# A change to a kernel

A Trainium2 kernel in Tile. Each change is traced through the code before it is run; then its result is given, and at the end why.

## The inputs

From the reference program:

~~~python
D_MODEL = 1024
BATCH = 1
SEQ = 1024
DEPTH = 2
N_MIXERS = 2
N_POOL_LAYERS = (DEPTH + 1) // 2
N_GDN_LAYERS = DEPTH // 2
PLE_DIM = 256
D_FF = 4 * D_MODEL
POOL_WINDOWS = (2, 4, 8, 16)
N_POOL_GROUPS = len(POOL_WINDOWS)
POOL_GROUP = D_MODEL // N_POOL_GROUPS
GDN_HEADS = 8
GDN_HEAD_DIM = 128
GDN_KEY_DIM = GDN_HEADS * GDN_HEAD_DIM
GDN_VAL_DIM = GDN_HEADS * GDN_HEAD_DIM
GDN_CONV_DIM = 2 * GDN_KEY_DIM + GDN_VAL_DIM
GDN_IN_DIM = GDN_CONV_DIM + GDN_VAL_DIM + 2 * GDN_HEADS
CONV_WIDTH = 4
CHUNK = 64
DEEPNORM_ALPHA = (2.0 * DEPTH) ** 0.25
DEEPNORM_BETA = (8.0 * DEPTH) ** -0.25
LN_EPS = 1e-5
RMS_EPS = 1e-6
L2_EPS = 1e-6
kernel_name = "pool_gdn_deepnorm_hybrid"
_drawn_inputs = setup_inputs
def setup_inputs(seed: int = 0) -> dict:
    key = jax.random.key(seed)
    ks = jax.random.split(key, 20)
    f32 = jnp.float32
    nrm = lambda k, s: jax.random.normal(k, s, f32)
    dt = jnp.exp(jax.random.uniform(ks[9], (N_GDN_LAYERS, GDN_HEADS), f32,
                                    math.log(1e-3), math.log(1e-1)))
    return {
        "x": nrm(ks[0], (BATCH, SEQ, D_MODEL)),
        "p": nrm(ks[1], (DEPTH, BATCH, SEQ, PLE_DIM)),
        "ln_gain": 1.0 + 0.02 * nrm(ks[2], (DEPTH, 2, D_MODEL)),
        "ln_bias": 0.02 * nrm(ks[3], (DEPTH, 2, D_MODEL)),
        "pool_w": nrm(ks[4], (N_POOL_LAYERS, N_POOL_GROUPS, POOL_GROUP, POOL_GROUP)) * (POOL_GROUP ** -0.5) * DEEPNORM_BETA,
        "pool_b": 0.02 * nrm(ks[5], (N_POOL_LAYERS, N_POOL_GROUPS, POOL_GROUP)),
        "pool_scale": 1.0 + 0.1 * nrm(ks[6], (N_POOL_LAYERS, D_MODEL)),
        "gdn_w_in": nrm(ks[7], (N_GDN_LAYERS, D_MODEL, GDN_IN_DIM)) * (D_MODEL ** -0.5),
        "gdn_conv": nrm(ks[8], (N_GDN_LAYERS, CONV_WIDTH, GDN_CONV_DIM)) * (CONV_WIDTH ** -0.5),
        "gdn_a_log": jnp.log(jax.random.uniform(ks[10], (N_GDN_LAYERS, GDN_HEADS), f32, 1.0, 16.0)),
        "gdn_dt_bias": dt + jnp.log(-jnp.expm1(-dt)),
        "gdn_norm_w": 1.0 + 0.02 * nrm(ks[11], (N_GDN_LAYERS, GDN_HEAD_DIM)),
        "gdn_w_out": nrm(ks[12], (N_GDN_LAYERS, GDN_VAL_DIM, D_MODEL)) * (GDN_VAL_DIM ** -0.5) * DEEPNORM_BETA,
        "mlp_w1": nrm(ks[13], (DEPTH, D_MODEL, D_FF)) * (D_MODEL ** -0.5),
        "mlp_w2": nrm(ks[14], (DEPTH, D_FF, D_MODEL)) * (D_FF ** -0.5) * DEEPNORM_BETA,
        "ple_gate_w": nrm(ks[15], (DEPTH, D_MODEL, D_MODEL)) * (D_MODEL ** -0.5),
        "ple_gate_b": 0.02 * nrm(ks[16], (DEPTH, D_MODEL)),
        "ple_proj": nrm(ks[17], (DEPTH, PLE_DIM, D_MODEL)) * (PLE_DIM ** -0.5),
    }
def setup_inputs(seed=0):
    import zlib
    import numpy as np
    out = dict(_drawn_inputs(seed))
    spreads = {}
    factors = {'pool_b': 3.969, 'gdn_a_log': 2.749, 'gdn_norm_w': 8.0, 'ple_gate_b': 8.0}
    for name, (base, spread) in spreads.items():
        noise = np.random.default_rng([zlib.crc32(name.encode()), seed]).standard_normal(out[name].shape)
        drawn = base * np.exp(spread * noise) if base else spread * noise
        out[name] = __import__('jax').numpy.asarray(drawn.astype(out[name].dtype))
    for name, factor in factors.items():
        out[name] = (out[name] * factor).astype(out[name].dtype)
    return out
~~~

## The kernel

This version passes the check below. Parts that the changes do not touch are left out, as marked.

~~~python
from contextlib import ExitStack
import concourse.bass as bass
import concourse.tile as tile
from concourse import mybir
from concourse._compat import with_exitstack
F32 = mybir.dt.float32
F32R = mybir.dt.float32r
BF16 = mybir.dt.bfloat16
I32 = mybir.dt.int32
AF = mybir.ActivationFunctionType
ALU = mybir.AluOpType
AX = mybir.AxisListType
P = 128
S = 1024
D = 1024
H = 8
WINDOWS = (2, 4, 8, 16)
ALPHA = 4.0 ** 0.25
LN_EPS = 1e-5
RMS_EPS = 1e-6
L2_EPS = 1e-6
RSQRT_SEED = 1597463007.0
ROW_GATE_B = 8
ROW_POOL_B = 10
ROW_POOL_S = 11
@with_exitstack
def trunk(ctx: ExitStack, tc: tile.TileContext, io: dict):
    nc = tc.nc
    V, A, G, T = nc.vector, nc.scalar, nc.gpsimd, nc.tensor
    const = ctx.enter_context(tc.tile_pool(name="const", bufs=1))
    big = ctx.enter_context(tc.tile_pool(name="big", bufs=10))
    wsm = ctx.enter_context(tc.tile_pool(name="wsm", bufs=2))
    rawp = ctx.enter_context(tc.tile_pool(name="rawp", bufs=3))
    tmp = ctx.enter_context(tc.tile_pool(name="tmp", bufs=6))
    psum = ctx.enter_context(tc.tile_pool(name="psum", bufs=8, space=bass.MemoryType.PSUM))
    dram = ctx.enter_context(tc.tile_pool(name="dram", bufs=1, space=bass.MemoryType.DRAM))
    uid = [0]
    def nm(s):
        uid[0] += 1
        return f"{s}_{uid[0]}"
    def new_big(dt, s):
        return big.tile([P, 4096], dt, tag="big", name=nm(s))
    def new_ps():
        return psum.tile([P, 512], F32, tag="ps", name=nm("ps"))
    def new_tmp(dt=F32, s="tmp"):
        return tmp.tile([P, 512], dt, tag="tmp", name=nm(s))
    def new_raw():
        return rawp.tile([P, 1024], F32, tag="raw", name=nm("raw"))
    h4 = lambda ap: ap.rearrange("p (h c) -> p h c", h=4)
    ps4 = lambda: h4(new_ps())
    def split(hi, lo, src):
        A.copy(hi, src)
        V.tensor_tensor(lo, src, hi.bitcast(F32), ALU.subtract)
    def mm3(ps, lh, ll, rh, rl, first, last):
        T.matmul(ps, lh, rh, start=first, stop=False)
        T.matmul(ps, lh, rl, start=False, stop=False)
        T.matmul(ps, ll, rh, start=False, stop=last)
    def load_wsm(src):
        raw = new_raw()
        nc.sync.dma_start(raw, src)
        wh = wsm.tile([P, 8, P], F32R, tag="wh", name=nm("wh"))
        wl = wsm.tile([P, 8, P], F32R, tag="wl", name=nm("wl"))
        split(wh, wl, raw.rearrange("p (k c) -> p k c", k=8))
        return wh, wl
    def load_bc(pool, row):
        t = pool.tile([P, D], F32, tag="bc", name=nm("bc"))
        nc.sync.dma_start(t, io["rows"][row].partition_broadcast(P))
        return t
    def rsqrt(y, v, t):
        V.tensor_scalar(y.bitcast(I32), v.bitcast(I32), -0.5, RSQRT_SEED, ALU.mult, ALU.add)
        for _ in range(3):
            V.tensor_tensor(t, y, y, ALU.mult)
            V.scalar_tensor_tensor(t, t, -0.5, v, ALU.mult, ALU.mult)
            V.scalar_tensor_tensor(y, t, 1.5, y, ALU.add, ALU.mult)
    def new_stats():
        st = const.tile([P, 8, 16], F32, tag="lnsm", name=nm("lnsm"), bufs=2)
        return lambda t: st[:, t, :]
    def layer_norm(y, sm, g, b):
        nmu, ss, v, hv, r, t = (sm[:, i:i + 1] for i in range(2, 8))
        V.tensor_scalar(nmu, sm[:, 0:1], sm[:, 1:2], -1.0 / D, ALU.add, ALU.mult)
        junk = tmp.tile([P, D], BF16, tag="tmp", name=nm("junk"))
        A.activation(junk, y, AF.Square, bias=nmu, accum_out=ss)
        V.scalar_tensor_tensor(y, y, nmu, g, ALU.add, ALU.mult)
        V.tensor_scalar(v, ss, 1.0 / D, LN_EPS, ALU.mult, ALU.add)
        V.tensor_scalar(hv, v, -0.5, None, ALU.mult)
        V.tensor_scalar(r.bitcast(I32), v.bitcast(I32), -0.5, RSQRT_SEED, ALU.mult, ALU.add)
        for _ in range(3):
            V.scalar_tensor_tensor(t, r, hv, r, ALU.mult, ALU.mult)
            V.scalar_tensor_tensor(r, t, 1.5, r, ALU.add, ALU.mult)
        V.scalar_tensor_tensor(y, y, r, b, ALU.mult, ALU.add)
    def transpose_split(y, x, t):
        xh, xl, o = x[0][t // 4], x[1][t // 4], (t % 4) * P
        pss = [ps4() for _ in range(2)]
        for q in range(2):
            for j in range(4):
                k = 4 * q + j
                T.transpose(pss[q][:, j, :], y[:, k * P:(k + 1) * P], ident)
        dst = [(z[:, 4 * q:4 * q + 4, o:o + P]) for z in (xh, xl) for q in range(2)]
        for q in range(2):
            A.copy(dst[q], pss[q])
        for q in range(2):
            V.tensor_tensor(dst[2 + q], pss[q], dst[q].bitcast(F32), ALU.subtract)
    def new_acc():
        a = [new_big(F32, "acc").rearrange("p (t c) -> p t c", t=4) for _ in range(2)]
        return lambda t: a[t // 4][:, t % 4, :]
    def new_xT():
        k8 = lambda s: new_big(F32R, s).rearrange("p (k c) -> p k c", k=8)
        return [k8("xh"), k8("xh")], [k8("xl"), k8("xl")]
    def new_wk():
        k8 = lambda s: new_big(F32R, s).rearrange("p (k c) -> p k c", k=8)
        return k8("wkh"), k8("wkl")
    def load_w_half(wk, src, nh):
        for kk in range(4):
            raw = new_raw().rearrange("p (k c) -> p k c", k=2)
            nc.sync.dma_start(
                raw, src[kk * 256:(kk + 1) * 256, nh * 512:(nh + 1) * 512].rearrange("(k p) c -> p k c", p=P))
            split(wk[0][:, 2 * kk:2 * kk + 2, :], wk[1][:, 2 * kk:2 * kk + 2, :], raw)
    def load_pe(i):
        out = []
        for src in (io["pT"][i], io["ple"][i]):
            dst = new_big(F32R, "pe").rearrange("p (z k c) -> p z k c", z=2, k=2)
            for k in range(2):
                raw = new_raw()
                nc.sync.dma_start(raw, src[k * P:(k + 1) * P, :])
                split(dst[:, 0, k, :], dst[:, 1, k, :], raw)
            out.append(dst)
        return out
    def cols(nh):
        return slice(nh * 512, (nh + 1) * 512)
    def gate_logits(x, wk, gb, t, nh):
        xh, xl, o = x[0][t // 4], x[1][t // 4], (t % 4) * P
        pg = new_ps()
        for k in range(8):
            mm3(pg, xh[:, k, o:o + P], xl[:, k, o:o + P], wk[0][:, k, :], wk[1][:, k, :], k == 0, k == 7)
        s = new_tmp()
        V.tensor_tensor(s, pg, gb[:, cols(nh)], ALU.add)
        A.activation(s, s, AF.Sigmoid)
        return s
    def gate_apply(pe, acc, s, t, nh):
        pT, pw = pe
        pp = new_ps()
        for k in range(2):
            mm3(pp, pT[:, 0, k, t * P:(t + 1) * P], pT[:, 1, k, t * P:(t + 1) * P],
                pw[:, 0, k, cols(nh)], pw[:, 1, k, cols(nh)], k == 0, k == 1)
        V.tensor_tensor(s, s, pp, ALU.mult)
        a = acc(t)[:, cols(nh)]
        V.scalar_tensor_tensor(a, a, ALPHA, s, ALU.mult, ALU.add)
    def gate(i, x, acc, wk, gb, early, pending):
        done = dict(early)
        pe = []
# ... lines 151 to 164 left out
        for t in range(8):
            s = gate_logits(x, wk, gb, t, 1)
            gate_apply(pe, acc, s, t, 1)
    def mlp(i, x, acc, g2, b2, finish, lag):
        xh, xl = x
        stats = new_stats()
        left = []
# ... lines 172 to 205 left out
    x2_d = dram.tile([S, D], F32, name="x2_d")
    sz_d = dram.tile([H, P, S], F32, name="sz_d")
    dt_d = dram.tile([8, 2, P, 512], F32, name="dt_d")
    ad_d = dram.tile([2, H, 8, 64, 64], F32, name="ad_d")
    a21_d = dram.tile([H, 8, 64, 64], F32, name="a21_d")
    t_d = dram.tile([H, 8, 64, 64], F32, name="t_d")
    xd_d = dram.tile([2, H, 8, 64, 64], F32, name="xd_d")
    raw = new_raw()
    nc.sync.dma_start(raw[:, 0:P], io["cmats"][:, 0, :])
    identr = const.tile([P, P], F32R, name="identr")
    V.tensor_copy(identr, raw[:, 0:P])
    ident = identr.bitcast(F32)
    def layer0(pool):
# ... lines 219 to 229 left out
        band = pool.tile([P, 8, P], F32R, tag="band", name="band", bufs=1)
# ... lines 231 to 238 left out
        pbr = pool.tile([P, D], F32, tag="bc", name="pbr")
# ... lines 240 to 243 left out
        bias = pool.tile([P, D], F32R, tag="bc", name="bias")
# ... lines 245 to 248 left out
        ones2 = const.tile([P, P], F32R, tag="ones2", name="ones2")
        V.tensor_copy(ones2, raw[:, 0:P])
        acc = new_acc()
        x1 = new_xT()
        wk = new_wk()
        stats = new_stats()
        early = []
        g1 = b1 = gb = None
        for step in range(11):
# ... lines 258 to 281 left out
            if t < 8:
# ... lines 283 to 287 left out
                for nh in range(2):
                    ps = new_ps()
                    for gg in range(2):
                        g = 2 * nh + gg
                        for k in range(2):
                            mm3(ps[:, gg * 256:(gg + 1) * 256], xh[:, 2 * g + k, :], xl[:, 2 * g + k, :],
                                pwt[:, 0, g, k, :], pwt[:, 1, g, k, :], k == 0, k == 1)
                    split(zh[:, cols(nh)], zl[:, cols(nh)], ps)
            if step == 3:
                load_w_half(wk, io["gate"][0], 0)
                gb = load_bc(pool, ROW_GATE_B)
            t = step - 3
            if 0 <= t < 8:
                transpose_split(acc(t), x1, t)
            t = step - 5
            if 0 <= t < 4:
                early.append((t, gate_logits(x1, wk, gb, t, 0)))
        g2, b2 = load_bc(pool, 1), load_bc(pool, 5)
        gate(0, x1, acc, wk, gb, early, [])
        x2 = new_xT()
        def finish(t):
            nc.sync.dma_start(x2_d[t * P:(t + 1) * P, :], acc(t))
            transpose_split(acc(t), x2, t)
        return x2, mlp(0, x1, acc, g2, b2, finish, 2)
    with tc.tile_pool(name="l0", bufs=4) as pool:
        x2, left = layer0(pool)
    def sm(pool, s, dt=F32):
        return pool.tile([P, 64], dt, tag=s, name=nm(s))
    def bc4(ap):
        return ap.unsqueeze(2).broadcast_to([P, 4, P])
    def chunk(tiles, n, h):
        return tiles[n // 4][:, h, (n % 4) * P:(n % 4 + 1) * P]
    def project(gd, pool, x2, left):
        xh, xl = x2
        raw = new_raw().rearrange("p (a c) -> p a c", a=8)[:, 0:5, :]
        nc.sync.dma_start(raw, io["cmats"][:, 1:6, :])
        cr = pool.tile([P, 5, P], F32R, name="cr")
        V.tensor_copy(cr, raw)
        um, lm, ones = (cr[:, a].bitcast(F32) for a in range(3))
        umr, negr = cr[:, 0], cr[:, 3]
        cw = pool.tile([P, 24, 4], F32, name="cw")
        nc.sync.dma_start(cw, io["conv"])
        nw = pool.tile([P, 1], F32, name="nw")
        nc.sync.dma_start(nw, io["norm_w"])
        hr = pool.tile([P, 2, 64], F32, name="hr")
        nc.sync.dma_start(hr, io["hrow"].partition_broadcast(P))
        halo = pool.tile([P, 24, 3], F32, name="halo")
        ba = pool.tile([64, S], F32, tag="u", name="ba")
        g = {}
        for s in ("beta", "ea", "g", "gl", "kn", "rk", "rt", "ca", "qn"):
            g[s] = sm(pool, s)
        for s in ("bvs", "nc1", "rs", "rs2"):
            g[s] = sm(gd, s)
        ghr = sm(pool, "gh", F32R)
        ex = gd.tile([P, 3, 64], F32, name="ex")
        eg = ex[:, 0, :]
        v3 = lambda t: t.rearrange("p (n h) -> p n h", n=8)
        def gates():
            pst = new_ps().rearrange("p (n c) -> p n c", n=8)
            for n in range(8):
                T.transpose(pst[:, n, :], ba[:, n * P:(n + 1) * P], ident[0:64, 0:64])
            z, e, s1, s2, q = (g[s] for s in ("kn", "rk", "rt", "ca", "qn"))
            beta, ea = g["beta"], g["ea"]
            V.tensor_tensor(v3(z), pst[:, :, 0:8], v3(hr[:, 1, :]), ALU.add)
            V.tensor_scalar(v3(beta), pst[:, :, 32:40], -1.0, 80.0, ALU.mult, ALU.min)
            V.scalar_tensor_tensor(e, z, -1.0, z, ALU.mult, ALU.min)
            A.activation(e, e, AF.Exp)
            A.activation(beta, beta, AF.Exp)
            A.activation(ea, hr[:, 0, :], AF.Exp)
            V.tensor_scalar(s1, e, 2.0, None, ALU.add)
            V.reciprocal(s1, s1)
            V.tensor_tensor(s1, s1, e, ALU.mult)
            V.tensor_tensor(s2, s1, s1, ALU.mult)
            V.tensor_scalar(q, s2, 1.0 / 17.0, None, ALU.mult)
            for c in (15, 13, 11, 9, 7, 5, 3):
                V.scalar_tensor_tensor(q, q, 1.0 / c, s2, ALU.add, ALU.mult)
            V.scalar_tensor_tensor(q, q, 1.0, s1, ALU.add, ALU.mult)
            V.tensor_scalar(z, z, 0.0, None, ALU.max)
            V.scalar_tensor_tensor(z, q, 2.0, z, ALU.mult, ALU.add)
            V.scalar_tensor_tensor(g["g"], ea, -1.0, z, ALU.mult, ALU.mult)
            V.tensor_copy(ghr, g["g"])
            V.tensor_tensor(g["gl"], g["g"], ghr.bitcast(F32), ALU.subtract)
            V.tensor_scalar(beta, beta, 1.0, None, ALU.add)
            V.reciprocal(beta, beta)
        def sums():
            psx = new_ps()[:, 0:192].rearrange("p (a c) -> p a c", a=3)
            for a, m in enumerate((um, lm, ones)):
                T.matmul(psx[:, a, :], m, g["g"], start=True, stop=True)
            A.activation(ex, psx, AF.Exp)
        dec = [new_big(F32, "dec").rearrange("p (n c) -> p n c", n=8) for _ in range(2)]
        masked = {}
        def decay_rhs(gi, n):
            rh, rl = new_tmp(F32R, "dh"), new_tmp(F32R, "dl")
            c = n * 8 + gi * 4
            m4 = lm.unsqueeze(1).broadcast_to([P, 4, P])
            V.tensor_tensor(h4(rh), m4, bc4(ghr.bitcast(F32)[:, c:c + 4]), ALU.mult)
            V.tensor_tensor(h4(rl), m4, bc4(g["gl"][:, c:c + 4]), ALU.mult)
            masked[gi, n] = rh, rl
        def decay(gi, n):
            rh, rl = masked.pop((gi, n))
            ps = new_ps()
            T.matmul(ps, umr, rh, start=True, stop=False)
            T.matmul(ps, umr, rl, start=False, stop=False)
            T.matmul(h4(ps), identr, negr.unsqueeze(1).broadcast_to([P, 4, P]), start=False, stop=True)
            A.activation(dec[gi][:, n, :], ps, AF.Exp)
        def decay_t(gi, n):
            ps = ps4()
            for j in range(4):
                T.transpose(ps[:, j, :], dec[gi][:, n, j * P:(j + 1) * P], ident)
            s = new_tmp()
            A.copy(h4(s), ps)
            nc.sync.dma_start(dt_d[n, gi], s)
        def norm2(tiles, out, h, half):
            ps = ps4()
            for j in range(4):
                T.transpose(ps[:, j, :], chunk(tiles, half * 4 + j, h), ident)
            s = h4(new_tmp())
            if out is g["kn"]:
                A.activation(s, ps, AF.Square)
                V.tensor_reduce(v3(out)[:, half * 4:half * 4 + 4, h], s, AX.X, ALU.add)
                return
            for j in range(4):
                c = (half * 4 + j) * 8 + h
                A.activation(s[:, j, :], ps[:, j, :], AF.Square, accum_out=out[:, c:c + 1])
        def scales(gi):
            c = slice(gi * 4, gi * 4 + 4)
            kn, rk, rt, ca, beta, bvs, nc1 = (v3(g[s])[:, :, c] for s in ("kn", "rk", "rt", "ca", "beta", "bvs", "nc1"))
            V.tensor_scalar(kn, kn, L2_EPS, None, ALU.add)
            rsqrt(rk, kn, rt)
            V.tensor_tensor(bvs, beta, rk, ALU.mult)
            V.scalar_tensor_tensor(ca, bvs, -1.0, rk, ALU.mult, ALU.mult)
            V.tensor_tensor(nc1, ca, v3(eg)[:, :, c], ALU.mult)
        def couple(gi, n):
            ps = ps4()
            at = h4(new_tmp(F32, "at"))
            for j in range(4):
                kc = chunk(K, n, gi * 4 + j)
                T.matmul(ps[:, j, :], kc, kc, start=True, stop=True)
            for j in range(4):
                c = n * 8 + gi * 4 + j
                V.scalar_tensor_tensor(at[:, j, :], ps[:, j, :], g["ca"][:, c:c + 1],
                                       dec[gi][:, n, j * P:(j + 1) * P], ALU.mult, ALU.mult)
            hs = slice(gi * 4, gi * 4 + 4)
            for b in range(2):
                r = slice(b * 64, b * 64 + 64)
                nc.sync.dma_start(ad_d[b, hs, n].rearrange("h i j -> i h j"), at[r, :, r])
            nc.sync.dma_start(a21_d[hs, n].rearrange("h i j -> i h j"), at[64:128, :, 0:64])
        lanes = {}
        def lanes_load():
            L = new_big(F32, "L").rearrange("p (i j) -> p i j", i=64)
            nc.sync.dma_start(L, ad_d.rearrange("b h n i j -> (b h n) i j"))
            lanes["L"] = L
        def substitute(m):
            L = lanes["L"]
            u = pool.tile([P, 1024], F32, tag="u", name=nm("u"))
            mid = (m + 65) // 2
            parts, o = [], 0
            for a, b in ((m + 1, mid), (mid, 64)):
                if b > a:
                    n = (b - a) * m
                    parts.append((a, b, u[:, o:o + n].rearrange("p (i j) -> p i j", j=m)))
                    o += n
            for a, b, v in parts:
                shape = [P, b - a, m]
                V.tensor_tensor(v, L[:, a:b, m:m + 1].broadcast_to(shape), L[:, m:m + 1, 0:m].broadcast_to(shape), ALU.mult)
            for a, b, v in parts:
                V.tensor_tensor(L[:, a:b, 0:m], L[:, a:b, 0:m], v, ALU.add)
        def lanes_store():
            L = lanes["L"]
            V.memset(L.rearrange("p i j -> p (i j)")[:, 0:4096:65], 1.0)
            nc.sync.dma_start(t_d.rearrange("h n i j -> (h n) i j"), L[0:64])
            lt = new_big(F32, "Lt").rearrange("p (i j) -> p i j", i=64)
            A.copy(lt, L.rearrange("p i j -> p j i"))
            nc.sync.dma_start(xd_d.rearrange("b h n i j -> (b h n) i j"), lt)
        def q_scales():
            qn, rs, rs2 = g["qn"], g["rs"], g["rs2"]
            V.tensor_scalar(qn, qn, L2_EPS, None, ALU.add)
            rsqrt(rs, qn, g["rt"])
            V.tensor_scalar(rs, rs, 128.0 ** -0.5, None, ALU.mult)
            V.tensor_tensor(rs2, rs, rs, ALU.mult)
            V.tensor_scalar(rs2, rs2, 1.0 / 128.0, None, ALU.mult)
        heads = {}
        def head_tile(s, hf):
            if (s, hf) not in heads:
                heads[s, hf] = new_big(F32, s).rearrange("p (h c) -> p h c", h=8)
            return heads[s, hf]
        def conv_a(s, h, j, hf, ps):
            xin = pool.tile([P, 516], F32, tag="xin", name=nm("xin"), bufs=2)
            y = head_tile(s, hf)[:, h, :]
            if hf:
                G.tensor_copy(xin[:, 0:3], halo[:, j, :])
            else:
                G.memset(xin[:, 0:3], 0.0)
            A.copy(xin[:, 3:515], ps)
# ... lines 482 to 484 left out
            for c in (2, 1, 0):
                V.scalar_tensor_tensor(y, xin[:, c:c + 512], cw[:, j, c:c + 1], y, ALU.mult, ALU.add)
            return lambda: A.activation(y, y, AF.Silu)
        def z_out(h, hf, ps):
            sg = new_tmp()
            A.activation(sg, ps, AF.Silu)
            A.activation(sg, sg, AF.Copy, scale=nw[:, 0:1])
            nc.sync.dma_start(sz_d[h, :, cols(hf)], sg)
        units = [("ba", 0, 0), ("K", 0, 0), ("ba", 0, 1), ("K", 0, 1)]
        units += [("K", h, hf) for h in range(1, 8) for hf in range(2)]
# ... lines 495 to 498 left out
        side = {}
        def at(u, f, *a):
            side.setdefault(u, []).append(lambda: f(*a))
        for k, f in enumerate(left):
            at(k, f)
        at(3, gates)
        at(5, sums)
        todo = [(gi, n) for gi in range(2) for n in range(8)]
        for k, (gi, n) in enumerate(todo):
            u = 5 + k // 2 * 2
            at(u, decay_rhs, gi, n)
            at(u + 1, decay, gi, n)
            at(u + 2 + k % 2, decay_t, gi, n)
        K = [head_tile("K", 0), head_tile("K", 1)]
        for k in range(16):
            at(4 + k, lambda k=k: norm2(K, g["kn"], k // 2, k % 2))
        at(12, scales, 0)
        at(20, scales, 1)
        for k, (gi, n) in enumerate(todo):
            at(14 + k if gi == 0 else 21 + (k - 8) // 2, couple, gi, n)
        at(25, lanes_load)
        m = 1
        for u in range(27, 51):
            for _ in range(2 if u < 33 else 3):
                if m < 63:
                    at(u, substitute, m)
                    m += 1
        assert m == 63
        at(50, lanes_store)
        for k in range(16):
            at(36 + k, lambda k=k: norm2([heads["Q", 0], heads["Q", 1]], g["qn"], k // 2, k % 2))
        w = {}
        def weights(k):
            if k < len(units):
                s, h, hf = units[k]
                key = (s, h) if s != "V" else (s, h, hf)
                if key not in w:
                    w[key] = load_wsm(io["w_in"][jof[s] + h])
                return w[key]
        fin = None
        for u, (s, h, hf) in enumerate(units):
            wh, wl = weights(u)
            weights(u + 1)
            ps = new_ps()
            for k in range(8):
                mm3(ps, wh[:, k, :], wl[:, k, :], xh[hf][:, k, :], xl[hf][:, k, :], k == 0, k == 7)
            fin = None
            if s == "ba":
                A.copy(ba[:, cols(hf)], ps[0:64, :])
            elif s == "z":
                z_out(h, hf, ps)
            else:
                fin = conv_a(s, h, jof[s] + h, hf, ps)
            for f in side.get(u, []):
                f()
            if fin:
                fin()
        q_scales()
        return heads, g, ex
    def chain(gd, pool, heads, g, ex):
        K, Q, VV = ([heads[s, 0], heads[s, 1]] for s in "KQV")
        eg, esuf, etot = ex[:, 0, :], ex[:, 1, :], ex[:, 2, :]
        St = pool.tile([P, 8, P], F32, tag="S", name="St")
        oT = []
        ctrs, pre = {}, {}
        groups = ((0, range(0, 4)), (1, range(4, 8)))
        g4 = lambda gi: slice(gi * 4, gi * 4 + 4)
        def load(n):
            X = wsm.tile([P, 8, P], F32, tag="wh", name=nm("X"))
            szt = wsm.tile([P, 8, P], F32, tag="wl", name=nm("szt"))
            G.memset(X[64:128, :, 0:64], 0.0)
            nc.sync.dma_start(X[0:64, :, 0:64], xd_d[0, :, n].rearrange("h i j -> i h j"))
            nc.sync.dma_start(X[64:128, :, 64:128], xd_d[1, :, n].rearrange("h i j -> i h j"))
            TA = pool.tile([P, 8, 64], F32, tag="TA", name=nm("TA"), bufs=2)
            nc.sync.dma_start(TA[0:64], t_d[:, n].rearrange("h i j -> i h j"))
            nc.sync.dma_start(TA[64:128], a21_d[:, n].rearrange("h i j -> i h j"))
            nc.sync.dma_start(szt, sz_d[:, :, n * P:(n + 1) * P].rearrange("h d t -> d h t"))
            dts = []
            for gi in range(2):
                dt = pool.tile([P, 512], F32, tag="dt", name=nm("dt"), bufs=4)
                nc.sync.dma_start(dt, dt_d[n, gi])
                dts.append(h4(dt))
            ctr = new_big(F32, "ctr").rearrange("p (a h c) -> p a h c", a=8, h=4)
            pre[n] = dict(X=X, szt=szt, TA=TA, dt=dts, c=ctr, wt={}, qkd={})
        def merge_a(n, gi):
            d = pre[n]
            pw = ps4()
            for j, h in enumerate(groups[gi][1]):
                T.matmul(pw[0:64, j, :], d["TA"][64:128, h, :], d["X"][64:128, h, :], start=True, stop=True)
            wt = h4(new_tmp(F32, "wt"))
            A.copy(wt[0:64], pw[0:64])
            d["wt"][gi] = wt
        def merge_b(n, gi):
            d = pre[n]
            px = ps4()
            for j, h in enumerate(groups[gi][1]):
                T.matmul(px[0:64, j, :], d["TA"][0:64, h, :], d["wt"][gi][0:64, j, :], start=True, stop=True)
            A.copy(d["X"][0:64, g4(gi), 64:128], px[0:64, :, 64:128])
        def kq(n, gi):
            d = pre[n]
            pq = ps4()
            for j, h in enumerate(groups[gi][1]):
                T.matmul(pq[:, j, :], chunk(K, n, h), chunk(Q, n, h), start=True, stop=True)
            V.tensor_tensor(d["dt"][gi], pq, d["dt"][gi], ALU.mult)
        def kv(n, gi):
            d = pre[n]
            c0 = n * 8 + gi * 4
            pk, pv = ps4(), ps4()
            for j, h in enumerate(groups[gi][1]):
                T.transpose(pk[:, j, :], chunk(K, n, h), ident)
            for j, h in enumerate(groups[gi][1]):
                T.transpose(pv[:, j, :], chunk(VV, n, h), ident)
            V.tensor_tensor(d["c"][:, gi], pk, bc4(esuf[:, c0:c0 + 4]), ALU.mult)
            V.tensor_tensor(d["c"][:, 2 + gi], pv, bc4(g["bvs"][:, c0:c0 + 4]), ALU.mult)
        def state_in(n, gi):
            if not n:
                return
            d, c0 = pre[n], n * 8 + gi * 4
            pk, pq = ps4(), ps4()
            for j, h in enumerate(groups[gi][1]):
                T.matmul(pk[:, j, :], chunk(K, n, h), St[:, h, :], start=True, stop=True)
            rp = d["c"][:, 2 + gi]
            for j in range(4):
                V.scalar_tensor_tensor(rp[:, j], pk[:, j], g["nc1"][:, c0 + j:c0 + j + 1], rp[:, j], ALU.mult, ALU.add)
            for j, h in enumerate(groups[gi][1]):
                T.matmul(pq[:, j, :], chunk(Q, n, h), St[:, h, :], start=True, stop=True)
            V.tensor_tensor(d["c"][:, 6 + gi], pq, bc4(eg[:, c0:c0 + 4]), ALU.mult)
        def solve(n, gi):
            d = pre[n]
            pv = ps4()
            for j, h in enumerate(groups[gi][1]):
                T.matmul(pv[:, j, :], d["X"][:, h, :], d["c"][:, 2 + gi, j], start=True, stop=True)
            A.copy(d["c"][:, 4 + gi], pv)
        def state_out(n, gi):
            if n == 7:
                return
            d, c0 = pre[n], n * 8 + gi * 4
            pS = ps4()
            for j, h in enumerate(groups[gi][1]):
                T.matmul(pS[:, j, :], d["c"][:, gi, j], d["c"][:, 4 + gi, j], start=True, stop=True)
            if not n:
                A.copy(St[:, g4(gi), :], pS)
                return
            for j, h in enumerate(groups[gi][1]):
                V.scalar_tensor_tensor(St[:, h, :], St[:, h, :], etot[:, c0 + j:c0 + j + 1], pS[:, j],
                                       ALU.mult, ALU.add)
        def output(n, gi):
            d = pre[n]
            po = ps4()
            o = d["c"][:, 6 + gi]
            for j in range(4):
                T.matmul(po[:, j, :], d["dt"][gi][:, j, :], d["c"][:, 4 + gi, j], start=True, stop=True)
            if n:
                V.tensor_tensor(o, o, po, ALU.add)
            else:
                A.copy(o, po)
        def norm(n):
            d = pre[n]
            f = pool.tile([P, 32], F32, tag="f", name=nm("f"), bufs=2)
            ss, ms, r, t = (f[:, 8 * a:8 * a + 8] for a in range(4))
            for gi in range(2):
                sq = h4(new_tmp(F32, "sq"))
                A.activation(sq, d["c"][:, 6 + gi], AF.Square)
                V.tensor_reduce(ss[:, g4(gi)], sq, AX.X, ALU.add)
            c = slice(n * 8, n * 8 + 8)
            V.tensor_tensor(ms, ss, g["rs2"][:, c], ALU.mult)
            V.tensor_scalar(ms, ms, RMS_EPS, None, ALU.add)
            rsqrt(r, ms, t)
            V.tensor_tensor(r, r, g["rs"][:, c], ALU.mult)
            for gi in range(2):
                o = d["c"][:, 6 + gi]
                for j in range(4):
                    A.activation(o[:, j], o[:, j], AF.Copy, scale=r[:, gi * 4 + j:gi * 4 + j + 1])
        def turn(n, gi):
            d = pre[n]
            if gi == 0 and n % 4 == 0:
                oT.append(new_big(F32, "oT").rearrange("p (h c) -> p h c", h=8))
            pt = ps4()
            for j in range(4):
                T.transpose(pt[:, j, :], d["c"][:, 6 + gi, j], ident)
            V.tensor_tensor(oT[n // 4][:, g4(gi), (n % 4) * P:(n % 4 + 1) * P], pt, d["szt"][:, g4(gi), :], ALU.mult)
        def both(f, n):
            if 0 <= n < 8:
                f(n, 0)
                f(n, 1)
        load(0)
        both(merge_a, 0)
        both(kq, 0)
        both(merge_b, 0)
        both(kv, 0)
        late = {}
        for n in range(8):
            both(state_in, n)
            if n < 7:
                load(n + 1)
            both(merge_a, n + 1)
            both(solve, n)
            both(kq, n + 1)
            both(state_out, n)
            both(output, n)
            both(turn, n - 1)
            norm(n)
            both(merge_b, n + 1)
            both(kv, n + 1)
            if n == 5:
                late["wk"] = new_wk()
                load_w_half(late["wk"], io["w_out"], 0)
                late["acc"] = new_acc()
                for t in range(8):
                    nc.sync.dma_start(late["acc"](t), x2_d[t * P:(t + 1) * P, :])
        both(turn, 7)
        return oT, late["wk"], late["acc"]
    with tc.tile_pool(name="gd", bufs=1) as gd:
        with tc.tile_pool(name="gdp", bufs=1) as pool:
            heads, g, ex = project(gd, pool, x2, left)
        with tc.tile_pool(name="gdc", bufs=1) as pool:
            oT, wk, acc = chain(gd, pool, heads, g, ex)
    with tc.tile_pool(name="l1", bufs=4) as pool:
        g1, b1 = load_bc(pool, 2), load_bc(pool, 6)
        stats = new_stats()
        x3 = new_xT()
        left = []
        for nh in range(2):
            if nh:
                load_w_half(wk, io["w_out"], 1)
            for t in range(8):
                oh = wsm.tile([P, 8, P], F32R, tag="wh", name=nm("oh"))
                ol = wsm.tile([P, 8, P], F32R, tag="wl", name=nm("ol"))
                split(oh, ol, oT[t // 4][:, :, (t % 4) * P:(t % 4 + 1) * P])
                ps = new_ps()
                for k in range(8):
                    mm3(ps, oh[:, k, :], ol[:, k, :], wk[0][:, k, :], wk[1][:, k, :], k == 0, k == 7)
                a = acc(t)[:, cols(nh)]
                V.scalar_tensor_tensor(a, a, ALPHA, ps, ALU.mult, ALU.add, accum_out=stats(t)[:, nh:nh + 1])
                if nh:
                    layer_norm(acc(t), stats(t), g1, b1)
                    left.append(lambda t=t: transpose_split(acc(t), x3, t))
                    if len(left) > 2:
                        left.pop(0)()
        gb = load_bc(pool, ROW_GATE_B + 1)
        load_w_half(wk, io["gate"][1], 0)
        g2, b2 = load_bc(pool, 3), load_bc(pool, 7)
        gate(1, x3, acc, wk, gb, [], left)
        mlp(1, x3, acc, g2, b2, lambda t: nc.sync.dma_start(io["out"][t * P:(t + 1) * P, :], acc(t)), 0)
def _layout(i):
    import numpy as np
# ... lines 745 to 762 left out
    a["hrow"] = np.concatenate([np.tile(i["gdn_a_log"].reshape(1, 8), (1, 8)),
                                np.tile(i["gdn_dt_bias"].reshape(1, 8), (1, 8))], axis=0)
# ... lines 765 to 781 left out
    first = [np.where((d >= 0) & (d < w), 1.0 / np.minimum(k[None, :] + 1.0, w), 0.0) - eye for w in WINDOWS]
# ... lines 783 to 785 left out
def kernel(**inputs):
    import concourse.bacc as _bacc
    import concourse.tile as _tile
    from concourse.bass_utils import run_bass_kernel_spmd as _run
    arrays = _layout(inputs)
    nc = _bacc.Bacc("TRN2", target_bir_lowering=False, num_devices=1, dynamic_dma_scratch_size=1024)
    io = {n: nc.dram_tensor(f"in_{n}", a.shape, F32, kind="ExternalInput").ap() for n, a in arrays.items()}
    io["out"] = nc.dram_tensor("out_0_dram", (S, D), F32, kind="ExternalOutput").ap()
    with _tile.TileContext(nc) as tc:
        trunk(tc, io)
    r = _run(nc, [{f"in_{n}": a for n, a in arrays.items()}], core_ids=[0])
    return r.results[0]["out_0_dram"].reshape(1, S, D)
~~~

## The check

Each version is built for the chip and then run in the instruction-level simulator with its race detector on. The run must end, and the outputs must be finite and agree with the reference within bounds. A version can fail by a data race, a semaphore race, a deadlock, NaN or inf, wrong values, a read of memory that it has not written, or a refusal by the build. The simulator fills memory that was never written with NaN and refuses most reads of bytes that still belong to an earlier tile. Tile gives a tile its slot at its first write; tiles of one tag take their slots in the order in which the code first writes them, while other ready work may be reordered; a deadlock over slots is found when the kernel is built.

## Change 1, to the kernel above

~~~diff
--- before.py
+++ after.py
@@ -317,7 +317,7 @@
         return ap.unsqueeze(2).broadcast_to([P, 4, P])
     def chunk(tiles, n, h):
         return tiles[n // 4][:, h, (n % 4) * P:(n % 4 + 1) * P]
-    def project(gd, pool, x2, left):
+    def project(gd, pool, x2, left, heads, g, ex, ahead):
         xh, xl = x2
         raw = new_raw().rearrange("p (a c) -> p a c", a=8)[:, 0:5, :]
         nc.sync.dma_start(raw, io["cmats"][:, 1:6, :])
@@ -333,13 +333,11 @@
         nc.sync.dma_start(hr, io["hrow"].partition_broadcast(P))
         halo = pool.tile([P, 24, 3], F32, name="halo")
         ba = pool.tile([64, S], F32, tag="u", name="ba")
-        g = {}
         for s in ("beta", "ea", "g", "gl", "kn", "rk", "rt", "ca", "qn"):
             g[s] = sm(pool, s)
         for s in ("bvs", "nc1", "rs", "rs2"):
             g[s] = sm(gd, s)
         ghr = sm(pool, "gh", F32R)
-        ex = gd.tile([P, 3, 64], F32, name="ex")
         eg = ex[:, 0, :]
         v3 = lambda t: t.rearrange("p (n h) -> p n h", n=8)
         def gates():
@@ -409,29 +407,30 @@
             for j in range(4):
                 c = (half * 4 + j) * 8 + h
                 A.activation(s[:, j, :], ps[:, j, :], AF.Square, accum_out=out[:, c:c + 1])
-        def scales(gi):
-            c = slice(gi * 4, gi * 4 + 4)
+        def scales(h0, h1):
+            c = slice(h0, h1)
             kn, rk, rt, ca, beta, bvs, nc1 = (v3(g[s])[:, :, c] for s in ("kn", "rk", "rt", "ca", "beta", "bvs", "nc1"))
             V.tensor_scalar(kn, kn, L2_EPS, None, ALU.add)
             rsqrt(rk, kn, rt)
             V.tensor_tensor(bvs, beta, rk, ALU.mult)
             V.scalar_tensor_tensor(ca, bvs, -1.0, rk, ALU.mult, ALU.mult)
             V.tensor_tensor(nc1, ca, v3(eg)[:, :, c], ALU.mult)
-        def couple(gi, n):
+        def couple(h, half):
             ps = ps4()
             at = h4(new_tmp(F32, "at"))
             for j in range(4):
-                kc = chunk(K, n, gi * 4 + j)
+                kc = chunk(K, half * 4 + j, h)
                 T.matmul(ps[:, j, :], kc, kc, start=True, stop=True)
             for j in range(4):
-                c = n * 8 + gi * 4 + j
+                n = half * 4 + j
+                c = n * 8 + h
                 V.scalar_tensor_tensor(at[:, j, :], ps[:, j, :], g["ca"][:, c:c + 1],
-                                       dec[gi][:, n, j * P:(j + 1) * P], ALU.mult, ALU.mult)
-            hs = slice(gi * 4, gi * 4 + 4)
+                                       dec[h // 4][:, n, h % 4 * P:(h % 4 + 1) * P], ALU.mult, ALU.mult)
+            ns = slice(half * 4, half * 4 + 4)
             for b in range(2):
                 r = slice(b * 64, b * 64 + 64)
-                nc.sync.dma_start(ad_d[b, hs, n].rearrange("h i j -> i h j"), at[r, :, r])
-            nc.sync.dma_start(a21_d[hs, n].rearrange("h i j -> i h j"), at[64:128, :, 0:64])
+                nc.sync.dma_start(ad_d[b, h, ns].rearrange("n i j -> i n j"), at[r, :, r])
+            nc.sync.dma_start(a21_d[h, ns].rearrange("n i j -> i n j"), at[64:128, :, 0:64])
         lanes = {}
         def lanes_load():
             L = new_big(F32, "L").rearrange("p (i j) -> p i j", i=64)
@@ -466,7 +465,6 @@
             V.tensor_scalar(rs, rs, 128.0 ** -0.5, None, ALU.mult)
             V.tensor_tensor(rs2, rs, rs, ALU.mult)
             V.tensor_scalar(rs2, rs2, 1.0 / 128.0, None, ALU.mult)
-        heads = {}
         def head_tile(s, hf):
             if (s, hf) not in heads:
                 heads[s, hf] = new_big(F32, s).rearrange("p (h c) -> p h c", h=8)
@@ -512,14 +510,15 @@
         K = [head_tile("K", 0), head_tile("K", 1)]
         for k in range(16):
             at(4 + k, lambda k=k: norm2(K, g["kn"], k // 2, k % 2))
-        at(12, scales, 0)
-        at(20, scales, 1)
-        for k, (gi, n) in enumerate(todo):
-            at(14 + k if gi == 0 else 21 + (k - 8) // 2, couple, gi, n)
-        at(25, lanes_load)
+        for h0, h1, u0, slots in ((0, 4, 12, (13, 13, 14, 14, 15, 16, 17, 18)), (4, 6, 16, (18, 19, 19, 20)),
+                                  (6, 7, 18, (20, 20)), (7, 8, 20, (21, 21))):
+            at(u0, scales, h0, h1)
+            for k, u in enumerate(slots):
+                at(u, couple, h0 + k // 2, k % 2)
+        at(22, lanes_load)
         m = 1
-        for u in range(27, 51):
-            for _ in range(2 if u < 33 else 3):
+        for u in range(24, 51):
+            for _ in range((u % 2 + 1 if u < 28 else 2) if u < 34 else 3):
                 if m < 63:
                     at(u, substitute, m)
                     m += 1
@@ -527,6 +526,8 @@
         at(50, lanes_store)
         for k in range(16):
             at(36 + k, lambda k=k: norm2([heads["Q", 0], heads["Q", 1]], g["qn"], k // 2, k % 2))
+        for u, f in ahead:
+            at(u, f)
         w = {}
         def weights(k):
             if k < len(units):
@@ -554,30 +555,31 @@
             if fin:
                 fin()
         q_scales()
-        return heads, g, ex
-    def chain(gd, pool, heads, g, ex):
-        K, Q, VV = ([heads[s, 0], heads[s, 1]] for s in "KQV")
+    def chain(gd, heads, g, ex):
+        hc = lambda s, n, h: heads[s, n // 4][:, h, n % 4 * P:(n % 4 + 1) * P]
         eg, esuf, etot = ex[:, 0, :], ex[:, 1, :], ex[:, 2, :]
-        St = pool.tile([P, 8, P], F32, tag="S", name="St")
         oT = []
-        ctrs, pre = {}, {}
+        pre = {}
+        St = None
         groups = ((0, range(0, 4)), (1, range(4, 8)))
         g4 = lambda gi: slice(gi * 4, gi * 4 + 4)
         def load(n):
-            X = wsm.tile([P, 8, P], F32, tag="wh", name=nm("X"))
-            szt = wsm.tile([P, 8, P], F32, tag="wl", name=nm("szt"))
+            if n:
+                X = wsm.tile([P, 8, P], F32, tag="wh", name=nm("X"))
+                szt = wsm.tile([P, 8, P], F32, tag="wl", name=nm("szt"))
+            else:
+                first = new_big(F32, "first").rearrange("p (a h c) -> p a h c", a=4, h=8)
+                X, szt = first[:, 0], first[:, 1]
             G.memset(X[64:128, :, 0:64], 0.0)
             nc.sync.dma_start(X[0:64, :, 0:64], xd_d[0, :, n].rearrange("h i j -> i h j"))
             nc.sync.dma_start(X[64:128, :, 64:128], xd_d[1, :, n].rearrange("h i j -> i h j"))
-            TA = pool.tile([P, 8, 64], F32, tag="TA", name=nm("TA"), bufs=2)
+            TA = gd.tile([P, 8, 64], F32, tag="TA", name=nm("TA"), bufs=2)
             nc.sync.dma_start(TA[0:64], t_d[:, n].rearrange("h i j -> i h j"))
             nc.sync.dma_start(TA[64:128], a21_d[:, n].rearrange("h i j -> i h j"))
             nc.sync.dma_start(szt, sz_d[:, :, n * P:(n + 1) * P].rearrange("h d t -> d h t"))
-            dts = []
-            for gi in range(2):
-                dt = pool.tile([P, 512], F32, tag="dt", name=nm("dt"), bufs=4)
-                nc.sync.dma_start(dt, dt_d[n, gi])
-                dts.append(h4(dt))
+            dt = new_raw().rearrange("p (g c) -> p g c", g=2)
+            nc.sync.dma_start(dt, dt_d[n].rearrange("g p c -> p g c"))
+            dts = [h4(dt[:, gi, :]) for gi in range(2)]
             ctr = new_big(F32, "ctr").rearrange("p (a h c) -> p a h c", a=8, h=4)
             pre[n] = dict(X=X, szt=szt, TA=TA, dt=dts, c=ctr, wt={}, qkd={})
         def merge_a(n, gi):
@@ -598,16 +600,16 @@
             d = pre[n]
             pq = ps4()
             for j, h in enumerate(groups[gi][1]):
-                T.matmul(pq[:, j, :], chunk(K, n, h), chunk(Q, n, h), start=True, stop=True)
+                T.matmul(pq[:, j, :], hc("K", n, h), hc("Q", n, h), start=True, stop=True)
             V.tensor_tensor(d["dt"][gi], pq, d["dt"][gi], ALU.mult)
         def kv(n, gi):
             d = pre[n]
             c0 = n * 8 + gi * 4
             pk, pv = ps4(), ps4()
             for j, h in enumerate(groups[gi][1]):
-                T.transpose(pk[:, j, :], chunk(K, n, h), ident)
-            for j, h in enumerate(groups[gi][1]):
-                T.transpose(pv[:, j, :], chunk(VV, n, h), ident)
+                T.transpose(pk[:, j, :], hc("K", n, h), ident)
+            for j, h in enumerate(groups[gi][1]):
+                T.transpose(pv[:, j, :], hc("V", n, h), ident)
             V.tensor_tensor(d["c"][:, gi], pk, bc4(esuf[:, c0:c0 + 4]), ALU.mult)
             V.tensor_tensor(d["c"][:, 2 + gi], pv, bc4(g["bvs"][:, c0:c0 + 4]), ALU.mult)
         def state_in(n, gi):
@@ -616,12 +618,12 @@
             d, c0 = pre[n], n * 8 + gi * 4
             pk, pq = ps4(), ps4()
             for j, h in enumerate(groups[gi][1]):
-                T.matmul(pk[:, j, :], chunk(K, n, h), St[:, h, :], start=True, stop=True)
+                T.matmul(pk[:, j, :], hc("K", n, h), St[:, h, :], start=True, stop=True)
             rp = d["c"][:, 2 + gi]
             for j in range(4):
                 V.scalar_tensor_tensor(rp[:, j], pk[:, j], g["nc1"][:, c0 + j:c0 + j + 1], rp[:, j], ALU.mult, ALU.add)
             for j, h in enumerate(groups[gi][1]):
-                T.matmul(pq[:, j, :], chunk(Q, n, h), St[:, h, :], start=True, stop=True)
+                T.matmul(pq[:, j, :], hc("Q", n, h), St[:, h, :], start=True, stop=True)
             V.tensor_tensor(d["c"][:, 6 + gi], pq, bc4(eg[:, c0:c0 + 4]), ALU.mult)
         def solve(n, gi):
             d = pre[n]
@@ -654,7 +656,7 @@
                 A.copy(o, po)
         def norm(n):
             d = pre[n]
-            f = pool.tile([P, 32], F32, tag="f", name=nm("f"), bufs=2)
+            f = gd.tile([P, 32], F32, tag="f", name=nm("f"), bufs=2)
             ss, ms, r, t = (f[:, 8 * a:8 * a + 8] for a in range(4))
             for gi in range(2):
                 sq = h4(new_tmp(F32, "sq"))
@@ -681,60 +683,76 @@
             if 0 <= n < 8:
                 f(n, 0)
                 f(n, 1)
-        load(0)
-        both(merge_a, 0)
-        both(kq, 0)
-        both(merge_b, 0)
-        both(kv, 0)
         late = {}
-        for n in range(8):
-            both(state_in, n)
-            if n < 7:
-                load(n + 1)
-            both(merge_a, n + 1)
-            both(solve, n)
-            both(kq, n + 1)
-            both(state_out, n)
-            both(output, n)
-            both(turn, n - 1)
-            norm(n)
-            both(merge_b, n + 1)
-            both(kv, n + 1)
-            if n == 5:
-                late["wk"] = new_wk()
-                load_w_half(late["wk"], io["w_out"], 0)
-                late["acc"] = new_acc()
-                for t in range(8):
-                    nc.sync.dma_start(late["acc"](t), x2_d[t * P:(t + 1) * P, :])
-        both(turn, 7)
-        return oT, late["wk"], late["acc"]
+        def prepare():
+            both(kq, 0)
+            both(merge_a, 0)
+            both(kv, 0)
+            both(merge_b, 0)
+        def run(pool, stats):
+            nonlocal St
+            St = pool.tile([P, 8, P], F32, tag="S", name="St")
+            fill = []
+            for n in range(8):
+                both(state_in, n)
+                if n < 7:
+                    load(n + 1)
+                    both(merge_a, n + 1)
+                if n == 7:
+                    fill.pop(0)()
+                both(solve, n)
+                both(kq, n + 1)
+                both(state_out, n)
+                if n == 7:
+                    fill.pop(0)()
+                both(output, n)
+                both(turn, n - 1)
+                norm(n)
+                both(merge_b, n + 1)
+                both(kv, n + 1)
+                if n == 5:
+                    wk = new_wk()
+                    load_w_half(wk, io["w_out"], 0)
+                    acc = new_acc()
+                    for t in range(8):
+                        nc.sync.dma_start(acc(t), x2_d[t * P:(t + 1) * P, :])
+                    fill = [lambda t=t: mix_out(oT, wk, acc, stats, t, 0) for t in range(8)]
+            for f in fill[:2]:
+                f()
+            both(turn, 7)
+            for f in fill[2:]:
+                f()
+            return oT, wk, acc
+        return lambda: load(0), prepare, run
+    def mix_out(oT, wk, acc, stats, t, nh):
+        oh = wsm.tile([P, 8, P], F32R, tag="wh", name=nm("oh"))
+        ol = wsm.tile([P, 8, P], F32R, tag="wl", name=nm("ol"))
+        split(oh, ol, oT[t // 4][:, :, (t % 4) * P:(t % 4 + 1) * P])
+        ps = new_ps()
+        for k in range(8):
+            mm3(ps, oh[:, k, :], ol[:, k, :], wk[0][:, k, :], wk[1][:, k, :], k == 0, k == 7)
+        a = acc(t)[:, cols(nh)]
+        V.scalar_tensor_tensor(a, a, ALPHA, ps, ALU.mult, ALU.add, accum_out=stats(t)[:, nh:nh + 1])
     with tc.tile_pool(name="gd", bufs=1) as gd:
+        heads, g = {}, {}
+        ex = gd.tile([P, 3, 64], F32, name="ex")
+        load0, prepare, run = chain(gd, heads, g, ex)
         with tc.tile_pool(name="gdp", bufs=1) as pool:
-            heads, g, ex = project(gd, pool, x2, left)
+            project(gd, pool, x2, left, heads, g, ex, [(64, load0), (65, prepare)])
         with tc.tile_pool(name="gdc", bufs=1) as pool:
-            oT, wk, acc = chain(gd, pool, heads, g, ex)
+            stats = new_stats()
+            oT, wk, acc = run(pool, stats)
     with tc.tile_pool(name="l1", bufs=4) as pool:
         g1, b1 = load_bc(pool, 2), load_bc(pool, 6)
-        stats = new_stats()
         x3 = new_xT()
         left = []
-        for nh in range(2):
-            if nh:
-                load_w_half(wk, io["w_out"], 1)
-            for t in range(8):
-                oh = wsm.tile([P, 8, P], F32R, tag="wh", name=nm("oh"))
-                ol = wsm.tile([P, 8, P], F32R, tag="wl", name=nm("ol"))
-                split(oh, ol, oT[t // 4][:, :, (t % 4) * P:(t % 4 + 1) * P])
-                ps = new_ps()
-                for k in range(8):
-                    mm3(ps, oh[:, k, :], ol[:, k, :], wk[0][:, k, :], wk[1][:, k, :], k == 0, k == 7)
-                a = acc(t)[:, cols(nh)]
-                V.scalar_tensor_tensor(a, a, ALPHA, ps, ALU.mult, ALU.add, accum_out=stats(t)[:, nh:nh + 1])
-                if nh:
-                    layer_norm(acc(t), stats(t), g1, b1)
-                    left.append(lambda t=t: transpose_split(acc(t), x3, t))
-                    if len(left) > 2:
-                        left.pop(0)()
+        load_w_half(wk, io["w_out"], 1)
+        for t in range(8):
+            mix_out(oT, wk, acc, stats, t, 1)
+            layer_norm(acc(t), stats(t), g1, b1)
+            left.append(lambda t=t: transpose_split(acc(t), x3, t))
+            if len(left) > 2:
+                left.pop(0)()
         gb = load_bc(pool, ROW_GATE_B + 1)
         load_w_half(wk, io["gate"][1], 0)
         g2, b2 = load_bc(pool, 3), load_bc(pool, 7)
~~~

### Trace

1. The diff, hunk by hunk.
 - `project` takes `heads, g, ex, ahead`; `ex` moves to the caller. No shapes change.
 - `scales(h0, h1)` works on a head range. `couple(h, half)` now handles one head and four chunks. It writes `ad_d[b, h, ns]` and `a21_d[h, ns]`, and reads `dec[h // 4][:, n, ...]`.
 - The schedule changes for `scales`, `couple`, `lanes_load` (25 to 22) and `substitute` (from 24).
 - `ahead` adds `load(0)` at unit 64 and `prepare` at 65.
 - `chain` is split into closures. `load(0)` takes `X, szt` from a `big` tile, `TA` and `f` move to `gd`, and `dt` moves to tag `raw`.
 - `run` interleaves `mix_out` for half 0, using tags `wh`, `wl` and `ps`. `stats` is created earlier, and the l1 loop keeps only half 1.

2. `couple` indices. `at` is [P, 4, 128] with j as chunk. `at[r, :, r]` is [64, 4, 64], and `ad_d[b, h, ns]` is [4, 64, 64] rearranged to `i n j`: 64, 4, 64. The scalar column `n * 8 + h` matches the layout of `g["ca"]`. The decay block for head h sits at offset `h % 4 * P` of `dec[h // 4]`, as `decay_rhs` lays it out with `c = n * 8 + gi * 4`. The addressing holds.

3. Are the head statistics ready for the moved `scales`? The K units for head h are 2+2h and 3+2h (from h=1), and `norm2` runs at 4+2h and 5+2h. Head 3 ends at 11, before `scales(0, 4)` at 12. Head 5 ends at 15, before 16. Head 6 ends at 17, before 18. Head 7 ends at 19, before 20. `beta` comes from `gates` at 3 and `eg` from `sums` at 5. This closes.

4. Is `dec` ready for the moved `couple`? The unchanged loop is `u = 5 + k // 2 * 2` with `at(u + 1, decay, gi, n)`, k running over gi 0 with n 0..7, then gi 1 with n 0..7.
 - k=0,1: decay at 6. k=6,7: u=11, decay at 12. So all of `dec[0]` is written by unit 12.
 - k=8,9 (gi 1, n 0,1): decay at 14. k=10,11 (n 2,3): 16. k=12,13 (n 4,5): 18. k=14,15 (n 6,7): u=5+14=19, decay at 20.

5. The `couple` slots against that.
 - Heads 0..3 use (13, 13, 14, 14, 15, 16, 17, 18), all after 12. Fine.
 - `(4, 6, 16, (18, 19, 19, 20))` with `at(u, couple, h0 + k // 2, k % 2)` gives couple(4,0) at 18, couple(4,1) at 19, couple(5,0) at 19 and couple(5,1) at 20.
 - couple(4,0) reads `dec[1]` n=0..3, written by 16. Fine.
 - couple(4,1) has half=1, so n = 4..7. n=4,5 were written at 18, but n=6,7 are written by `decay` at 20. Unit 19 only runs `decay_rhs` for them, which fills `masked`, not `dec`.

6. Could something else put those bytes there, or reorder the read after the write? The only writer of `dec[gi][:, n, :]` is `A.activation(dec[gi][:, n, :], ps, AF.Exp)` in `decay`. Side functions run as `for f in side.get(u, [])` inside the ascending unit loop, so the read at 19 is traced before the write at 20. Dependencies follow traced order, so the later write becomes a write after a read and is held behind `couple`. No schedule gives `couple` the right values. The old schedule started gi 1 at unit 21, after the last decay.

7. What do the bytes hold? `dec[1]` got its slot at its first write, n=0 at unit 14. Columns 3072..4095 of that tile have not been written under its name. Its slot is one of ten `big` slots used by layer 0, so the bytes belong to an earlier tile (or were never written). The `V.scalar_tensor_tensor` for j=2 reads `dec[1][:, 6, 0:128]` and j=3 reads `dec[1][:, 7, 0:128]`: both uncovered.

8. couple(5,1) at 20: `decay` for k=14,15 was appended to side[20] in the earlier `todo` loop, so it precedes it. Heads 6 and 7 at 20 and 21 likewise follow. Only couple(4,1) is early. `lanes_load` at 22 follows the last `couple` at 21.

9. `big` slots at unit 64: x2 takes at most 4, and K, Q, V take 2 each, making 8. `first` and the ctr tile make 10 of 10. `dec`, `L` and `Lt` have no later accessors. The unit order for Q, z and V is left out, but this count bounds it.

10. SBUF bytes beside `gdp`: big 163840, wsm 16384, rawp 12288, tmp 12288, const 2048, in all 206848. `gd` now has 1024 + 768 + 4096 (TA) + 256 (f) = 6144. `gdp` has cr 2560, cw 384, nw 32, hr 512, halo 288, u 4096, nine small 2304, gh 256 and xin 4160 padded, in all 14592. The sum is 227584. The Trainium skill's SBUF page gives 224 KiB active, 229376, less the descriptor scratch; `dynamic_dma_scratch_size=1024` suggests about 228,200 remain, about 600 bytes over the need. The printed tiles of layer 0 alone already reach 206848 + 16384 + 4096 = 227328, which supports that limit. No refusal is shown.

11. `wl` at n=7: `ol` of the first `mix_out` needs the slot of `szt` 6, freed by `turn(6)`, which is coded later. Does `turn(6)` need anything behind `ol`? Its `ps` tile comes after the two mix `ps` tiles, whose first matmul needs only `oh`. The first `oh` takes X6's slot and the second X7's after `solve(7)`. PSUM has 8 slots for 8 tiles (mix 2, solve 2, output 2, turn 2). No cycle appears.

12. `prepare` at 65 runs before `fin()` of that unit. kq(0) and kv(0) read only half 0. `load(0)` reads `sz_d` columns 0..127. The full order is omitted, yet the V key with `hf` suggests V is split by half; nothing printed contradicts it. `rs` and `rs2` are first used in `norm`, after `q_scales`.

13. Forecast. One fault is certain on every schedule: couple(4,1) at unit 19 reads chunks 6 and 7 of `dec[1]` before unit 20 writes them. It comes long before the new code at unit 64. The checker should meet it as a read of bytes the tile has not written, ahead of any NaN or wrong output.

Verdict before the run: it reads memory that it has not written, or goes out of bounds (chance of passing: 3 in 100).

### Result

The version read memory that it had not written, or went out of bounds.

~~~text
RuntimeError: Attempt to read data for sbuf tensor dec_625_5802 (id: 358) accessed memory that's potentially conflicting with
  - hl_540_5060 (line 42, id: 302)
~~~

## Trying a fix

Steps 5 and 7 already found this fault. `dec_625_5802` (id 358) is likely the `dec[1]` read by couple(4,1) at unit 19. `hl_540_5060` (id 302, line 42) is likely the earlier `big` tile whose bytes still fill chunks 6 and 7.

~~~diff
--- before.py
+++ after.py
@@ -511,5 +511,5 @@
         for k in range(16):
             at(4 + k, lambda k=k: norm2(K, g["kn"], k // 2, k % 2))
-        for h0, h1, u0, slots in ((0, 4, 12, (13, 13, 14, 14, 15, 16, 17, 18)), (4, 6, 16, (18, 19, 19, 20)),
+        for h0, h1, u0, slots in ((0, 4, 12, (13, 13, 14, 14, 15, 16, 17, 18)), (4, 6, 16, (18, 20, 19, 20)),
                                   (6, 7, 18, (20, 20)), (7, 8, 20, (21, 21))):
             at(u0, scales, h0, h1)
~~~

`side[20]` already holds the decays of chunks 6 and 7 when couple(4,1) is appended, so its reads follow their writes. The three other half-1 couples of heads 5 to 7 run at 20, 20 and 21, also behind them, and `lanes_load` stays at 22. Unit 20 now carries four couples, each with short-lived tiles. The remaining risk is what the first fault hid: ten `big` slots at unit 64, about 600 bytes of SBUF margin, and slot order in `run`. Chance of passing: 77 in 100.

The patched version passed the check.

The run passed, so moving `couple(4, 1)` to unit 20 cures the fault for the checker; no run of the patched version on a chip is shown. It gives up one unit of the earlier start of that couple and keeps `lanes_load` at 22. By the printed schedule no other couple precedes its decays, so no further place needs mending. The later hunks passed only together with the rest, and none was tested alone.

## Why change 1 failed

A traced read gets only what earlier traced code wrote, and within one unit of this kernel the order of appending to `side` decides. Before the change the gi 1 couples began at unit 21, behind the last decay at 20, which protected these reads.

A chip would be harmed too, though no chip run is shown: no wait can order the read after a write traced later, so stale factors would enter `ad_d` and `a21_d`.

The trace in hindsight. The forecast was right. Step 5 decided it, with steps 4, 6 and 7 giving the write order and the stale columns. Step 9 is false: "x2 takes at most 4, and K, Q, V take 2 each, making 8" adds 4 and 6, which is 10, and `first` and ctr would make 12; ten holds only if two x2 tiles are already free at unit 64, and the unit order is partly left out. Step 12 rested on that order too. The patched version passed with the unit 64 and 65 code, the space and the `mix_out` order unchanged, which settles the doubts of steps 9 to 12 for the checker. No second fault showed.

To carry over. When consumers in a hand-made unit schedule are moved earlier or regrouped along another axis, compute for each one the latest producer unit over every index it now reads, and within an equal unit check the order in which the two were appended.
